# A change to a kernel

A Trainium2 kernel in Tile. Each change is traced through the code before it is run; then its result is given, and at the end why.

## The inputs

From the reference program:

~~~python
D_MODEL = 1024
BATCH = 1
SEQ = 1024
DEPTH = 1
FOX_HEADS = 8
FOX_DIM = 64
FOX_W = FOX_HEADS * FOX_DIM
DSA_HEADS = 8
DSA_DIM = 64
DSA_W = DSA_HEADS * DSA_DIM
IDX_HEADS = 8
IDX_DIM = 64
TOPK_MAX = 256
D_FF = 2816
QB = 128
ALPHA = (2.0 * DEPTH) ** 0.25
BETA = (8.0 * DEPTH) ** -0.25
LN_EPS = 1e-5
NEG_INF = -1e30
IDX_SCALE = (IDX_HEADS ** -0.5) * (IDX_DIM ** -0.5)
IN_WIDTHS = (FOX_W, FOX_W, FOX_W, FOX_HEADS,
             DSA_W, DSA_W, DSA_W, IDX_HEADS * IDX_DIM, IDX_DIM, IDX_HEADS,
             D_MODEL, D_MODEL)
IN_SCALES = (1.0, 1.0, BETA, 1.0,
             1.0, 1.0, BETA, 1.0, 1.0, 1.0,
             1.0, 1.0)
N_IN = sum(IN_WIDTHS)
kernel_name = "fox_dsa_gated_hybrid_deepnorm"
_drawn_inputs = setup_inputs
def setup_inputs(seed: int = 0) -> dict:
    key = jax.random.key(seed)
    keys = jax.random.split(key, 32)
    f32 = jnp.float32
    def nrm(k, shape, fan_in, scale=1.0):
        return jax.random.normal(k, shape, f32) * (scale * fan_in ** -0.5)
    x = jax.random.normal(keys[0], (BATCH, SEQ, D_MODEL), f32)
    in_keys = jax.random.split(keys[1], len(IN_WIDTHS))
    w_in = jnp.concatenate(
        [nrm(kk, (DEPTH, D_MODEL, w), D_MODEL, s)
         for kk, w, s in zip(in_keys, IN_WIDTHS, IN_SCALES)], axis=-1)
    b_forget = jax.random.uniform(keys[2], (DEPTH, FOX_HEADS), f32, 1.0, 6.0)
    w_branch_a = nrm(keys[3], (DEPTH, FOX_W, D_MODEL), FOX_W)
    w_branch_b = nrm(keys[4], (DEPTH, DSA_W, D_MODEL), DSA_W)
    w_out = nrm(keys[5], (DEPTH, D_MODEL, D_MODEL), D_MODEL, BETA)
    ln1_g = 1.0 + 0.02 * jax.random.normal(keys[6], (DEPTH, D_MODEL), f32)
    ln1_b = 0.02 * jax.random.normal(keys[7], (DEPTH, D_MODEL), f32)
    w_ffn_in = nrm(keys[8], (DEPTH, D_MODEL, 2 * D_FF), D_MODEL, BETA)
    w_ffn_out = nrm(keys[9], (DEPTH, D_FF, D_MODEL), D_FF, BETA)
    ln2_g = 1.0 + 0.02 * jax.random.normal(keys[10], (DEPTH, D_MODEL), f32)
    ln2_b = 0.02 * jax.random.normal(keys[11], (DEPTH, D_MODEL), f32)
    return {"x": x, "w_in": w_in, "b_forget": b_forget,
            "w_branch_a": w_branch_a, "w_branch_b": w_branch_b, "w_out": w_out,
            "ln1_g": ln1_g, "ln1_b": ln1_b,
            "w_ffn_in": w_ffn_in, "w_ffn_out": w_ffn_out,
            "ln2_g": ln2_g, "ln2_b": ln2_b}
def setup_inputs(seed=0):
    import zlib
    import numpy as np
    out = dict(_drawn_inputs(seed))
    spreads = {}
    factors = {'ln1_g': 2.732, 'ln1_b': 2.854, 'ln2_g': 2.926, 'ln2_b': 2.83}
    for name, (base, spread) in spreads.items():
        noise = np.random.default_rng([zlib.crc32(name.encode()), seed]).standard_normal(out[name].shape)
        drawn = base * np.exp(spread * noise) if base else spread * noise
        out[name] = __import__('jax').numpy.asarray(drawn.astype(out[name].dtype))
    for name, factor in factors.items():
        out[name] = (out[name] * factor).astype(out[name].dtype)
    return out
~~~

## The kernel

This version passes the check below.

~~~python
from contextlib import ExitStack
from itertools import chain
import concourse.bass as bass
import concourse.tile as tile
from concourse import mybir
from concourse._compat import with_exitstack
F32 = mybir.dt.float32
F32R = mybir.dt.float32r
BF = mybir.dt.bfloat16
I32 = mybir.dt.int32
AF = mybir.ActivationFunctionType
OP = mybir.AluOpType
AX = mybir.AxisListType
PS = bass.MemoryType.PSUM
DR = bass.MemoryType.DRAM
L = 1024
D = 1024
KT = 8
H = 8
NB = 8
FC = 22
ALPHA = 2.0 ** 0.25
LN_EPS = 1e-5
NEG = -1e30
SENT = -3e38
BIG = 2.0 ** 100
TOPK = 256
IDXT = 7
LAG = 2
W = (1, 1, 1, 1)
PW = 512
BIS = ((7, 6, 5),)
IDX_SCALE = (8 ** -0.5) * (64 ** -0.5)
NMM, NT = 2, 2
AHEAD, LASTC = 4, 6
NG = (1, 1, 2, 2, 2, 2, 2, 4)
ORDER = (3, 0, 2, 1)
PHB, PLB = 3, 3
A1 = (1, 2, 2, 2)
VD, LEAD, KSEL = 4, 5, 31
C_FQ, C_FK, C_FV, C_DQ, C_DK, C_DV, C_IQ, C_GA, C_GB, C_MISC = 0, 4, 8, 12, 16, 20, 24, 28, 36, 44
@with_exitstack
def trunk_kernel(ctx: ExitStack, tc: tile.TileContext, xT, xn, wt, wbr, wout, wfi, wfo,
                 lnp, bf, alq, alk, out):
    nc = tc.nc
    te, dve, act, pool, sp = nc.tensor, nc.vector, nc.scalar, nc.gpsimd, nc.sync
    def open_pool(name, bufs=1, **kw):
        s = ExitStack()
        p = s.enter_context(tc.tile_pool(name=name, bufs=bufs, reuse_waits="tile", **kw))
        return p, s
    cst, _c = open_pool("cst")
    ctx.enter_context(_c)
    dram, _d = open_pool("dram", space=DR)
    ctx.enter_context(_d)
    wp, _w = open_pool("wp")
    ctx.enter_context(_w)
    xm, _x = open_pool("xm")
    def f(ap):
        return ap.bitcast(F32)
    jp = wp.tile([128, 128], I32, name="jp", tag="wraw", bufs=2)
    pool.iota(jp, pattern=[[1, 128]], base=0, channel_multiplier=-1)
    identf = cst.tile([128, 128], F32, name="identf")
    dve.tensor_scalar(identf, jp, 0.0, None, op0=OP.is_equal)
    identb = cst.tile([128, 128], BF, name="identb")
    dve.tensor_copy(identb, identf)
    cmask = cst.tile([128, 128], BF, name="cmask")
    dve.tensor_scalar(cmask, jp, 0.0, NEG, op0=OP.is_gt, op1=OP.mult)
    sgn = cst.tile([128, 6, 8], F32, name="sgn")
    wab = cst.tile([128, 6, 8], F32, name="wab")
    epsb = cst.tile([128, 1], F32, name="epsb")
    dve.memset(epsb, LN_EPS)
    def load_w(src, hi=None, lo=None):
        raw = wp.tile([128, 1024], F32, name="wraw", tag="wraw", bufs=2)
        sp.dma_start(raw, src)
        if hi is None:
            hi = wp.tile([128, 1024], F32R, name="whi", tag="whi", bufs=2)
            lo = wp.tile([128, 1024], F32R, name="wlo", tag="wlo", bufs=2)
        act.activation(hi, raw, AF.Copy)
        pool.tensor_tensor(lo, raw, f(hi), op=OP.subtract)
        return hi, lo
    def mm3(ps, terms, first=True, last=True):
        n = len(terms)
        for i, (ah, al, bh, bl) in enumerate(terms):
            te.matmul(ps, ah, bh, start=(first and i == 0), stop=False)
            te.matmul(ps, al, bh, start=False, stop=False)
            te.matmul(ps, ah, bl, start=False, stop=(last and i == n - 1))
    XH = [xm.tile([128, KT, 512], F32R, name=f"xh{h}", tag="x", bufs=4) for h in range(2)]
    XL = [xm.tile([128, KT, 512], F32R, name=f"xl{h}", tag="x", bufs=4) for h in range(2)]
    def proj_half(ps, w, half, m=128, c0=0, n=512):
        hi, lo = w
        mm3(ps, [(hi[:, k * 128:k * 128 + m], lo[:, k * 128:k * 128 + m],
                  XH[half][:, k, c0:c0 + n], XL[half][:, k, c0:c0 + n]) for k in range(KT)])
    psA, _psA = open_pool("psA", space=PS)
    def ps_mm():
        return psA.tile([128, 512], F32, name="mm", tag="mm", bufs=NMM)
    def ps_s(nch):
        return psA.tile([128, nch, 512], F32, name="S", tag=f"S{nch}", bufs=1)
    odr = [dram.tile([4, 128, L], F32, name=f"odr{b}") for b in range(2)]
    gdr = [dram.tile([8, 128, L], F32, name=f"gdr{b}") for b in range(2)]
    mdr = dram.tile([8, 128, L], F32, name="mdr")
    fbd = dram.tile([H, 8, L], F32, name="fbd")
    ald = dram.tile([H, 2, L], F32, name="ald")
    alkd = dram.tile([2, L], F32, name="alkd")
    ydr = [dram.tile([128, D], F32, name=f"ydr{t}") for t in range(NB)]
    hdr = [dram.tile([2, 128, 512], F32, name=f"hdr{c}") for c in range(FC)]
    mk, _mk = open_pool("mk")
    SM = {i: mk.tile([128, 128 * (i + 1)], F32, name=f"sm{i}") for i in range(2, 8)}
    stk, _stk = open_pool("stk")
    idx, _idx = open_pool("idx")
    def load_raw(src):
        raw = wp.tile([128, 1024], F32, name="wraw", tag="wraw", bufs=2)
        sp.dma_start(raw, src)
        return raw
    def split_w(raw, eng):
        hi = wp.tile([128, 1024], F32R, name="whi", tag="whi", bufs=2)
        lo = wp.tile([128, 1024], F32R, name="wlo", tag="wlo", bufs=2)
        act.activation(hi, raw, AF.Copy)
        eng.tensor_tensor(lo, raw, f(hi), op=OP.subtract)
        return hi, lo
    rawm = load_raw(wt[C_MISC])
    for h in range(2):
        for k in range(KT):
            xr = idx.tile([128, 512], F32, name="xr", tag=("t4", "r")[k % 2], bufs=(4, 3)[k % 2])
            sp.dma_start(xr, xT[k][:, h * 512:h * 512 + 512])
            act.activation(XH[h][:, k, :], xr, AF.Copy)
            dve.tensor_tensor(XL[h][:, k, :], xr, f(XH[h][:, k, :]), op=OP.subtract)
            if h == 0 and k == 0:
                whm, wlm = split_w(rawm, dve)
        if h == 0:
            raw0 = load_raw(wt[C_IQ])
    ik1 = idx.tile([128, L], F32R, name="ik1")
    ik2 = idx.tile([128, L], F32R, name="ik2")
    iwT = idx.tile([8, L], F32, name="iwT", tag="t4", bufs=4)
    bft = cst.tile([128, 1], F32, name="bft")
    sp.dma_start(bft[32:40], bf)
    z = idx.tile([128, L], F32, name="z", tag="t4", bufs=4)
    for h in range(2):
        s = slice(h * 512, h * 512 + 512)
        ps = ps_mm()
        proj_half(ps, (whm, wlm), h)
        act.activation(ik1[64:128, s], ps[64:128], AF.Copy)
        dve.tensor_tensor(ik2[64:128, s], ps[64:128], f(ik1[64:128, s]), op=OP.subtract)
        act.activation(iwT[0:8, s], ps[0:8], AF.Copy, scale=IDX_SCALE)
        dve.tensor_scalar(z[32:40, s], ps[32:40], bft[32:40], None, op0=OP.add)
    sp.dma_start(f(ik1[0:64]), f(ik1[64:128]))
    sp.dma_start(f(ik2[0:64]), f(ik2[64:128]))
    pw = psA.tile([128, 6, 8], F32, name="pw", tag="T", bufs=NT)
    for b in range(6):
        te.transpose(pw[:, b, :], iwT[0:8, (b + 2) * 128:(b + 3) * 128], identf[0:8, 0:8])
    act.activation(wab, pw, AF.Abs)
    act.activation(sgn, pw, AF.Sign)
    R = slice(32, 40)
    def t4(name):
        return idx.tile([128, L], F32, name=name, tag="t4", bufs=4)
    e = t4("e")
    act.activation(e[R], z[R], AF.Abs)
    act.activation(e[R], e[R], AF.Exp, scale=-1.0)
    u = t4("u")
    dve.tensor_scalar(u[R], e[R], 1.0, None, op0=OP.add)
    ln = t4("ln")
    act.activation(ln[R], u[R], AF.Ln)
    dve.scalar_tensor_tensor(e[R], u[R], 1.0, e[R], op0=OP.subtract, op1=OP.subtract)
    act.activation(u[R], ln[R], AF.Exp, scale=-1.0)
    dve.tensor_tensor(e[R], e[R], u[R], op=OP.mult)
    dve.tensor_tensor(ln[R], ln[R], e[R], op=OP.subtract)
    dve.scalar_tensor_tensor(z[R], z[R], 0.0, ln[R], op0=OP.min, op1=OP.subtract)
    one = idx.tile([128, 128], F32, name="one")
    dve.memset(one, 1.0)
    cs = e
    for b in range(NB):
        s = slice(b * 128, b * 128 + 128)
        dve.tensor_tensor_scan(cs[R, s], one[R], z[R, s], 0.0, op0=OP.mult, op1=OP.add)
    tot = cst.tile([128, NB], F32, name="tot")
    off = cst.tile([128, NB], F32, name="off")
    dve.tensor_copy(tot[R], cs[R].rearrange("p (b t) -> p b t", b=NB)[:, :, 127])
    dve.tensor_tensor_scan(off[R], one[R, :NB], tot[R], 0.0, op0=OP.mult, op1=OP.add)
    dve.tensor_tensor(off[R], off[R], tot[R], op=OP.subtract)
    dve.tensor_tensor(cs[R].rearrange("p (b t) -> p b t", b=NB),
                      cs[R].rearrange("p (b t) -> p b t", b=NB),
                      off[R][:, :, None].to_broadcast([8, NB, 128]), op=OP.add)
    rr = [idx.tile([128, L], F32R, name=f"rr{i}", tag="t4", bufs=4) for i in range(2)]
    act.activation(rr[0][R], cs[R], AF.Copy)
    dve.tensor_tensor(rr[1][R], cs[R], f(rr[0][R]), op=OP.subtract)
    sp.dma_start(fbd[:, 0, :], f(rr[0][R]))
    sp.dma_start(fbd[:, 1, :], f(rr[1][R]))
    r2 = [idx.tile([128, L], F32R, name=f"r2{i}", tag="t4", bufs=4) for i in range(2)]
    for i in range(2):
        act.activation(r2[i][R], f(rr[i][R]), AF.Copy, scale=-1.0)
        sp.dma_start(fbd[:, 6 + i, :], f(r2[i][R]))
    on = idx.tile([128, L], F32R, name="on", tag="t4", bufs=4)
    act.activation(on[R], cs[R], AF.Copy, scale=0.0, bias=1.0)
    for r in (2, 3, 4, 5):
        sp.dma_start(fbd[:, r, :], f(on[R]))
    ar = idx.tile([128, L], F32, name="ar", tag="t4", bufs=4)
    sp.dma_start(ar[0:16], alq)
    sp.dma_start(ar[32:34], alk)
    arr = idx.tile([128, L], F32R, name="arr", tag="t4", bufs=4)
    act.activation(arr[0:16], ar[0:16], AF.Copy)
    act.activation(arr[32:34], ar[32:34], AF.Copy)
    sp.dma_start(ald.rearrange("h r t -> (h r) t"), f(arr[0:16]))
    sp.dma_start(alkd, f(arr[32:34]))
    for c in range(4):
        w = split_w(raw0, pool) if c == 0 else load_w(wt[C_IQ + c])
        iq = [idx.tile([128, 768], F32R, name="iq", tag="iq", bufs=4) for _ in range(2)]
        for q, (half, c0, n, d0) in enumerate(((0, 256, 256, 0), (1, 0, 512, 256))):
            ps = ps_mm()
            proj_half(ps[:, :n], w, half, c0=c0, n=n)
            for a in range(2):
                src = ps[a * 64:a * 64 + 64, :n]
                t = iq[a][:, d0:d0 + n]
                act.activation(t[0:64], src, AF.Copy)
                dve.tensor_tensor(t[64:128], src, f(t[0:64]), op=OP.subtract)
        for a in range(2):
            h = 2 * c + a
            for i in range(2, 8):
                n = 128 * (i + 1)
                nch = 1 if n <= 512 else 2
                m = n // nch
                if nch == 1 and i == 2:
                    S = [psA.tile([128, 512], F32, name="S", tag="O", bufs=1)]
                elif i == IDXT:
                    S = [psA.tile([128, 512], F32, name="S", tag="T", bufs=NT) for _ in range(2)]
                else:
                    S = [ps_s(nch)]
                lq = iq[a][:, (i - 2) * 128:(i - 1) * 128]
                r = idx.tile([128, L], F32, name="r", tag="r", bufs=3)
                rv = r[:, :n].rearrange("p (a b) -> p a b", a=nch)
                for x in range(nch):
                    o = S[x][:, :m] if len(S) == nch == 2 else (S[0][:, x, :m] if nch == 2 or i == 3 else S[0][:, :m])
                    te.matmul(o, lq, ik1[:, x * m:x * m + m], start=True, stop=False)
                    te.matmul(o, lq, ik2[:, x * m:x * m + m], start=False, stop=True)
                    if len(S) == nch:
                        act.activation(rv[:, x], o, AF.Relu, scale=wab[:, i - 2, h:h + 1])
                if len(S) < nch:
                    act.activation(rv, S[0][:, :, :m], AF.Relu, scale=wab[:, i - 2, h:h + 1])
                if h == 0:
                    dve.tensor_scalar(SM[i], r[:, :n], sgn[:, i - 2, h:h + 1], None, op0=OP.mult)
                else:
                    dve.scalar_tensor_tensor(SM[i], r[:, :n], sgn[:, i - 2, h:h + 1], SM[i],
                                             op0=OP.mult, op1=OP.add)
    for i in range(2, 8):
        dg = SM[i][:, i * 128:]
        pool.affine_select(dg, dg, pattern=[[-1, 128]], base=0, channel_multiplier=1,
                           compare_op=OP.is_ge, fill=NEG)
    _idx.close()
    def select_by_max(i):
        for _ in range(TOPK // 8):
            m8 = mk.tile([128, 8], F32, name="m8", tag="m8", bufs=2)
            dve.max(m8, SM[i])
            dve.match_replace(SM[i], m8, SM[i], SENT)
        dve.tensor_scalar(SM[i], SM[i], SENT, -BIG, op0=OP.not_equal, op1=OP.mult)
    def select_by_bisection(blocks, tag):
        nb = len(blocks)
        def st(n, dt=I32):
            return mk.tile([128, nb], dt, name=f"{n}{tag}")
        u, mp, nt, a, u1, v1, t = (st(n) for n in ("u", "mp", "nt", "a", "u1", "v1", "t"))
        s, thr, k = (st(n, F32) for n in ("s", "thr", "k"))
        for x, i in enumerate(blocks):
            dve.memset(thr[:, x:x + 1], float(2 * TOPK - 1 - 128 * (i + 1)))
        def count(bias):
            for x, i in enumerate(blocks):
                j = at.tile([128, L], BF, name="junk", tag="junk", bufs=1)
                act.activation(j[:, :128 * (i + 1)], SM[i], AF.Sign, bias=bias(x), accum_out=s[:, x:x + 1])
            dve.tensor_tensor(a, s, thr, op=OP.is_ge)
        count(lambda x: 0.0)
        dve.tensor_scalar(u, a, 31, None, op0=OP.logical_shift_left)
        dve.tensor_scalar(mp, a, 1, None, op0=OP.subtract)
        dve.tensor_scalar(mp, mp, 0x7FFFFFFF, None, op0=OP.bitwise_and)
        for b in range(30, -1, -1):
            dve.scalar_tensor_tensor(nt, u, 1 << b, mp, op0=OP.bitwise_or, op1=OP.bitwise_xor)
            count(lambda x: f(nt)[:, x:x + 1])
            dve.scalar_tensor_tensor(u, a, b, u, op0=OP.logical_shift_left, op1=OP.bitwise_or)
        dve.tensor_scalar(u1, u, 0xFFFF, None, op0=OP.bitwise_and)
        dve.tensor_scalar(u1, u1, 1, None, op0=OP.add)
        dve.tensor_scalar(t, u, 16, None, op0=OP.logical_shift_right)
        dve.tensor_scalar(v1, u1, 16, None, op0=OP.logical_shift_right)
        dve.tensor_tensor(t, t, v1, op=OP.add)
        dve.tensor_scalar(u1, u1, 0xFFFF, None, op0=OP.bitwise_and)
        dve.scalar_tensor_tensor(u1, t, 16, u1, op0=OP.logical_shift_left, op1=OP.bitwise_or)
        dve.tensor_scalar(mp, mp, -0x80000000, None, op0=OP.bitwise_xor)
        dve.tensor_tensor(v1, u1, mp, op=OP.bitwise_xor)
        for x, i in enumerate(blocks):
            j = at.tile([128, L], BF, name="junk", tag="junk", bufs=1)
            dve.tensor_scalar(j[:, :128 * (i + 1)], SM[i], f(v1)[:, x:x + 1], 0.0, op0=OP.is_ge, op1=OP.add,
                              accum_out=s[:, x:x + 1])
        dve.tensor_scalar(a, s, float(TOPK), None, op0=OP.is_ge)
        dve.tensor_scalar(a, a, 31, 31, op0=OP.logical_shift_left, op1=OP.arith_shift_right)
        dve.tensor_tensor(v1, u, u1, op=OP.bitwise_xor)
        dve.tensor_tensor(v1, v1, a, op=OP.bitwise_and)
        dve.tensor_tensor(v1, v1, u, op=OP.bitwise_xor)
        dve.tensor_tensor(v1, v1, mp, op=OP.bitwise_xor)
        dve.tensor_scalar(t, v1, 0x7FFFFFFF, None, op0=OP.bitwise_and)
        dve.tensor_scalar(k, f(t), 2.0 ** -126, None, op0=OP.is_ge)
        dve.tensor_tensor(k, k, f(v1), op=OP.mult)
        for x, i in enumerate(blocks):
            S, ki, ci = SM[i], k[:, x:x + 1], s[:, x:x + 1]
            j = at.tile([128, L], BF, name="junk", tag="junk", bufs=1)
            dve.tensor_scalar(j[:, :128 * (i + 1)], S, ki, 0.0, op0=OP.is_gt, op1=OP.add, accum_out=ci)
            dve.tensor_scalar(ci, ci, -1.0, float(TOPK), op0=OP.mult, op1=OP.add)
            for c in range(0, 128 * (i + 1), 512):
                m = min(512, 128 * (i + 1) - c)
                Sc = S[:, c:c + m]
                e = at.tile([128, 512], BF, name="e", tag="e")[:, :m]
                cum = at.tile([128, 512], F32, name="cum", tag="cum")[:, :m]
                dve.tensor_scalar(e, Sc, ki, None, op0=OP.is_equal)
                dve.tensor_tensor_scan(cum, e, e, 0.0, op0=OP.add, op1=OP.max)
                dve.scalar_tensor_tensor(e, cum, ci, e, op0=OP.is_le, op1=OP.mult)
                if c + m < 128 * (i + 1):
                    dve.tensor_tensor(ci, ci, cum[:, m - 1:m], op=OP.subtract)
                dve.scalar_tensor_tensor(Sc, Sc, ki, e, op0=OP.is_gt, op1=OP.add)
                dve.tensor_scalar(Sc, Sc, BIG, BIG, op0=OP.mult, op1=OP.subtract)
    at, _at = open_pool("at")
    def proj_steps(ps, w, half):
        hi, lo = w
        for k in range(KT):
            mm3(ps, [(hi[:, k * 128:k * 128 + 128], lo[:, k * 128:k * 128 + 128],
                      XH[half][:, k], XL[half][:, k])], k == 0, k == KT - 1)
            yield
    def gate(br, c):
        w = load_w(wt[(C_GA, C_GB)[br] + c])
        for h in range(2):
            ps = ps_mm()
            yield from proj_steps(ps, w, h)
            g = at.tile([128, 512], F32, name="g", tag="g", bufs=2)
            act.activation(g, ps, AF.Tanh, scale=0.5)
            sp.dma_start(gdr[br][c, :, h * 512:h * 512 + 512], g)
    def project(br, pr, made):
        qc, kc, vc = ((C_FQ, C_FK, C_FV), (C_DQ, C_DK, C_DV))[br]
        T = [[stk.tile([128, L], F32R, name=nm, tag=nm, bufs=3) for nm in ("Q1", "K1", "Q2", "K2")]
             for _ in range(2)]
        w = load_w(wt[qc + pr])
        for h in range(2):
            s = slice(h * 512, h * 512 + 512)
            ps = ps_mm()
            yield from proj_steps(ps, w, h)
            for a in range(2):
                Q1 = T[a][0]
                src = ps[a * 64:a * 64 + 64]
                act.activation(Q1[0:64, s], src, AF.Copy, scale=0.125)
                dve.scalar_tensor_tensor(Q1[64:128, s], src, 0.125, f(Q1[0:64, s]),
                                         op0=OP.mult, op1=OP.subtract)
        w = load_w(wt[kc + pr])
        for h in range(2):
            s = slice(h * 512, h * 512 + 512)
            ps = ps_mm()
            yield from proj_steps(ps, w, h)
            for a in range(2):
                K1, K2 = T[a][1], T[a][3]
                src = ps[a * 64:a * 64 + 64]
                act.activation(K1[0:64, s], src, AF.Copy)
                dve.tensor_tensor(K2[0:64, s], src, f(K1[0:64, s]), op=OP.subtract)
        for a in range(2):
            hd = 2 * pr + a
            Q1, K1, Q2, K2 = T[a]
            sp.dma_start(f(Q2[0:64]), f(Q1[0:64]))
            sp.dma_start(f(K1[64:128]), f(K1[0:64]))
            if br == 0:
                sp.dma_start(f(Q2[64:68]), fbd[hd, 0:4])
                sp.dma_start(f(K2[64:68]), fbd[hd, 4:8])
            else:
                sp.dma_start(f(Q2[64:66]), ald[hd])
                sp.dma_start(f(K2[64:66]), alkd)
        V = [at.tile([128, NB, 128], F32R, name="V", tag="V", bufs=3) for _ in range(2)]
        made += [t + [v] for t, v in zip(T, V)]
        w = load_w(wt[vc + pr])
        vT = []
        def turn_v(h):
            tv = ps_mm().rearrange("p (t c) -> p t c", t=4)
            for t in range(4):
                te.transpose(tv[:, t, :], vT[h][:, t * 128:t * 128 + 128], identf)
            for a in range(2):
                src = tv[:, :, a * 64:a * 64 + 64]
                hv = V[a][:, h * 4:h * 4 + 4, 0:64]
                act.activation(hv, src, AF.Copy)
                dve.tensor_tensor(V[a][:, h * 4:h * 4 + 4, 64:128], src, f(hv), op=OP.subtract)
        for h in range(2):
            ps = ps_mm()
            for k, _ in enumerate(proj_steps(ps, w, h)):
                if h and k == VD:
                    turn_v(0)
                yield
            vT.append(at.tile([128, 512], F32, name="vT", tag="g", bufs=2))
            act.activation(vT[h], ps, AF.Copy)
        late.append(lambda: turn_v(1))
    def weigh(br, G, P, Q1, K1, Q2, K2):
        nb = 4 if br == 0 else 2
        if True:
            for i in (2 * G, 2 * G + 1):
                n = 128 * (i + 1)
                nn = max(n, 256)
                nch = 1 if n <= 512 else 2
                m = nn // nch
                S = ps_s(nch)
                qs = slice(i * 128, i * 128 + 128)
                diag = br == 0 or i < 2
                d0 = i * 128 - (nch - 1) * m
                for x in range(nch):
                    ks = slice(x * m, x * m + m)
                    te.matmul(S[:, x, :m], Q1[:, qs], K1[:, ks], start=True, stop=False)
                    if diag and x == nch - 1:
                        te.matmul(S[:, x, d0:d0 + 128], identb, cmask, start=False, stop=False)
                    te.matmul(S[:, x, :m], Q2[:64 + nb, qs], K2[:64 + nb, ks], start=False, stop=True)
                m = n // nch
                Sv = S[:, :nch, :m]
                p = at.tile([128, L], F32, name="p", tag="p", bufs=4)[:, :n]
                pv = p.rearrange("p (a b) -> p a b", a=nch)
                st = at.tile([128, 4], F32, name="st", tag="st", bufs=6)
                if diag:
                    dve.tensor_reduce(st[:, 1:2], Sv, axis=AX.XY, op=OP.max, negate=True)
                    act.activation(pv, Sv, AF.Exp, bias=st[:, 1:2], accum_out=st[:, 2:3])
                else:
                    dve.tensor_tensor_reduce(pv, Sv, SM[i].rearrange("p (a b) -> p a b", a=nch), 1.0, SENT,
                                             op0=OP.add, op1=OP.max, accum_out=st[:, 0:1])
                    dve.tensor_scalar(st[:, 1:2], st[:, 0:1], -1.0, None, op0=OP.mult)
                    act.activation(p, p, AF.Exp, bias=st[:, 1:2], accum_out=st[:, 2:3])
                dve.reciprocal(st[:, 3:4], st[:, 2:3])
                for c in range(0, n, PW):
                    pc = p[:, c:min(n, c + PW)]
                    pool.tensor_scalar(pc, pc, st[:, 3:4], 1.0, op0=OP.mult, op1=OP.mult)
                P.append(p)
                yield
    def average(br, hd, G, P, V):
        if True:
            O = psA.tile([128, 256], F32, name="O", tag="O", bufs=1)
            def turn(y):
                T = psA.tile([128, 512], F32, name="T", tag="T", bufs=NT)
                ph = at.tile([128, 512], F32R, name="ph", tag="ph", bufs=PHB)
                pl = at.tile([128, 512], F32R, name="pl", tag="pl", bufs=PLB)
                last = y == G
                blocks = [(1, 0, 0), (2, 0, 1), (3, 1, 1)] if last else \
                    [(0, 0, 0), (1, 0, 1), (2, 1, 0), (3, 1, 1)]
                if last:
                    blocks = [(2, 0, 0), (3, 0, 1), (1, 1, 1)]
                    c = 128
                    pool.memset(f(ph[:, 0:128]), 0.0)
                    pool.memset(f(pl[:, 0:128]), 0.0)
                else:
                    c = 0
                for s, jj, qq in blocks:
                    j = 2 * y + jj
                    te.transpose(T[:, s * 128:s * 128 + 128], P[qq][:, j * 128:j * 128 + 128], identf)
                act.activation(ph[:, c:], T[:, c:], AF.Copy)
                dve.tensor_tensor(pl[:, c:], T[:, c:], f(ph[:, c:]), op=OP.subtract)
                return last, ph, pl
            def gather(y, last, ph, pl):
                for jj in range(2):
                    j = 2 * y + jj
                    r0 = ((1 - jj) if last else jj) * 256
                    te.matmul(O, V[:, j, :], ph[:, r0:r0 + 256], start=(j == 0), stop=False)
                    te.matmul(O, V[:, j, :], pl[:, r0:r0 + 256], start=False, stop=(last and jj == 1))
            ready = []
            for y in range(G + 1):
                ready.append(turn(y))
                yield
                if len(ready) > LAG:
                    gather(y - LAG, *ready.pop(0))
                    if y < G or ready:
                        yield
            while ready:
                gather(G + 1 - len(ready), *ready.pop(0))
                if ready:
                    yield
            o = at.tile([64, 256], F32, name="o", tag="o", bufs=3)
            act.activation(o, O[64:128], AF.Copy)
            dve.tensor_tensor(o, O[0:64], o, op=OP.add)
            r0 = (hd % 2) * 64
            sp.dma_start(odr[br][hd // 2, r0:r0 + 64, G * 256:G * 256 + 256], o)
            yield
    def branch(br, oh, ol, emit):
        for k in range(4):
            raw = bp.tile([128, L], F32, name="oraw", tag="oraw", bufs=2)
            sp.dma_start(raw, odr[br][k])
            act.activation(oh[k], raw, AF.Copy)
            dve.tensor_tensor(ol[k], raw, f(oh[k]), op=OP.subtract)
        for c in range(8):
            if c % 2 == 0:
                wh, wl = load_w(wbr[br, c // 2])
            b0 = (c % 2) * 512
            for h in range(2):
                s = slice(h * 512, h * 512 + 512)
                g = bp.tile([128, 512], F32, name="g", tag="g", bufs=4)
                sp.dma_start(g, gdr[br][c, :, s])
                ps = ps_b()
                mm3(ps, [(wh[:, b0 + k * 128:b0 + k * 128 + 128], wl[:, b0 + k * 128:b0 + k * 128 + 128],
                          oh[k][:, s], ol[k][:, s]) for k in range(4)])
                dve.scalar_tensor_tensor(g, g, 1.0, ps, op0=OP.add, op1=OP.mult)
                emit(c, h, g)
            if c % 2:
                k = br * 4 + c // 2
                load_w(wout[k * 128:k * 128 + 128], WOH[k], WOL[k])
    gates = [gate(br, c) for br in range(2) for c in range(8)]
    units = [[] for _ in range(8)]
    late = []
    def filler():
        count = 0
        for n in range(8):
            for g in [gates.pop(0) for _ in range(NG[n])] + \
                    ([project(*divmod(n + 1, 4), units[n + 1])] if n < 7 else []):
                for _ in g:
                    count += 1
                    if late and count >= VD:
                        late.pop()()
                    yield
                count = 0
        while late:
            late.pop()()
    total = [16 * g + (48 if n < 7 else 0) for n, g in enumerate(NG)]
    done = [0]
    def fill(work, upto):
        while done[0] < upto:
            done[0] += 1
            next(work, None)
    def scores(k, P):
        n, a, G = todo[k]
        return weigh(n // 4, G, P, *units[n][a][:4])
    todo = [(n, a, G) for n in range(8) for a in range(2) for G in ORDER]
    order = tc.manual_schedule(engines={te.engine})
    order.__enter__()
    for _ in project(0, 0, units[0]):
        pass
    work = filler()
    P = []
    for _ in scores(0, P):
        fill(work, done[0] + LEAD)
    lead = done[0]
    for k, (n, a, G) in enumerate(todo):
        Pn = []
        ahead = scores(k + 1, Pn) if k < 63 else iter(())
        back = average(n // 4, 2 * (n % 4) + a, G, P, units[n][a][4])
        nb = 2 * (G + 1)
        slots = [back] * nb
        slots.insert(A1[G], ahead)
        slots.insert(0, ahead)
        if k == KSEL:
            for blocks in BIS:
                select_by_bisection(blocks, blocks[0])
            for i in range(2, 8):
                if not any(i in blocks for blocks in BIS):
                    select_by_max(i)
        at0 = done[0]
        part = sum(W[g] for _, _, g in todo[8 * n:k + 1])
        goal = sum(total[:n]) + total[n] * part // (2 * sum(W)) + lead * (64 - k) // 64
        for x, g in enumerate(slots):
            next(g, None)
            fill(work, at0 + (goal - at0) * (x + 1) // len(slots))
        for g in (ahead, back):
            for _ in g:
                pass
        P = Pn
    for _ in work:
        pass
    order.__exit__(None, None, None)
    _at.close()
    _psA.close()
    psB, _psB = open_pool("psB", space=PS)
    def ps_b():
        return psB.tile([128, 512], F32, name="ob", tag="ob", bufs=6)
    _stk.close()
    _mk.close()
    bp, _bp = open_pool("bp")
    wo, _wo = open_pool("wo", side="right")
    WOH, WOL = [], []
    for k in range(KT):
        WOH.append(wo.tile([128, D], F32R, name=f"woh{k}"))
        WOL.append(wo.tile([128, D], F32R, name=f"wol{k}"))
    OA = [xm.tile([128, 4, L], F32R, name=f"oa{x}", tag="x", bufs=4) for x in range(2)]
    MH, ML = [], []
    for h in range(2):
        MH.append(xm.tile([128, KT, 512], F32R, name=f"mh{h}", tag="x", bufs=4))
        ML.append(xm.tile([128, KT, 512], F32R, name=f"ml{h}", tag="x", bufs=4))
    OB = [[bp.tile([128, L], F32R, name=f"ob{x}{k}") for k in range(4)] for x in range(2)]
    def emit_b(c, h, g):
        m = bp.tile([128, 512], F32, name="m", tag="m", bufs=2)
        sp.dma_start(m, mdr[c, :, h * 512:h * 512 + 512])
        dve.tensor_tensor(g, g, m, op=OP.add)
        act.activation(MH[h][:, c], g, AF.Copy, scale=0.5)
        dve.scalar_tensor_tensor(ML[h][:, c], g, 0.5, f(MH[h][:, c]), op0=OP.mult, op1=OP.subtract)
    branch(0, [OA[0][:, k] for k in range(4)], [OA[1][:, k] for k in range(4)],
           lambda c, h, g: sp.dma_start(mdr[c, :, h * 512:h * 512 + 512], g))
    branch(1, OB[0], OB[1], emit_b)
    _bp.close()
    order = tc.manual_schedule(engines={te.engine})
    order.__enter__()
    fin, _fin = open_pool("fin")
    Y = [fin.tile([128, D], F32, name=f"y{t}") for t in range(NB)]
    for t in range(NB):
        sp.dma_start(Y[t], xn[t * 128:t * 128 + 128])
    def ln_vec(pool_, i):
        v = pool_.tile([128, D], F32, name=f"ln{i}")
        sp.dma_start(v, lnp[i:i + 1].to_broadcast([128, D]))
        return v
    def add_half(y, ns, ps, bs, n):
        dve.scalar_tensor_tensor(y[:, ns], y[:, ns], ALPHA, ps, op0=OP.mult, op1=OP.add)
        dve.bn_stats(bs[:, n, :], y[:, ns])
    def layer_norm(pool_, y, bs, g, b, spread=False):
        mv = pool_.tile([128, 6], F32, name="mv", tag="mv", bufs=2)
        dve.bn_aggr(mv[:, 0:2], bs)
        act.activation(mv[:, 2:3], mv[:, 1:2], AF.Sqrt, bias=epsb)
        dve.reciprocal(mv[:, 3:4], mv[:, 2:3])
        dve.tensor_scalar(mv[:, 4:5], mv[:, 1:2], LN_EPS, mv[:, 3:4], op0=OP.add, op1=OP.mult)
        dve.scalar_tensor_tensor(mv[:, 5:6], mv[:, 4:5], -0.5, mv[:, 3:4], op0=OP.mult, op1=OP.mult)
        dve.scalar_tensor_tensor(mv[:, 4:5], mv[:, 5:6], 1.5, mv[:, 3:4], op0=OP.add, op1=OP.mult)
        for n in range(2):
            ns = slice(n * 512, n * 512 + 512)
            dve.scalar_tensor_tensor(y[:, ns], y[:, ns], mv[:, 0:1], g[:, ns], op0=OP.subtract, op1=OP.mult)
            if spread:
                act.activation(y[:, ns], y[:, ns], AF.Copy, scale=mv[:, 4:5])
                pool.tensor_tensor(y[:, ns], y[:, ns], b[:, ns], op=OP.add)
            else:
                dve.scalar_tensor_tensor(y[:, ns], y[:, ns], mv[:, 4:5], b[:, ns], op0=OP.mult, op1=OP.add)
            yield ns
    def turn_x1(t):
        out = []
        for q in range(2):
            tp = psB.tile([128, 4, 128], F32, name="tp", tag="tp", bufs=2)
            for k in range(4):
                te.transpose(tp[:, k, :], Y[t][:, (q * 4 + k) * 128:(q * 4 + k) * 128 + 128], identf)
            out.append(tp)
        return out
    x0h = xm.tile([128, KT, 512], F32R, name="x0h", tag="x", bufs=4)
    x0l = xm.tile([128, KT, 512], F32R, name="x0l", tag="x", bufs=4)
    x1h = xm.tile([128, KT, 512], F32R, name="x1h", tag="x", bufs=4)
    x1l = xm.tile([128, KT, 512], F32R, name="x1l", tag="x", bufs=4)
    B11, B21 = ((x0h[:, q * 4:q * 4 + 4], x0l[:, q * 4:q * 4 + 4]) for q in range(2))
    B22, T1 = ((x1h[:, q * 4:q * 4 + 4], x1l[:, q * 4:q * 4 + 4]) for q in range(2))
    def first_half(t):
        s = slice(t * 128, t * 128 + 128)
        for tp, (h, l) in zip(turn_x1(t), (B11, B21)):
            act.activation(h[:, :, s], tp, AF.Copy)
            dve.tensor_tensor(l[:, :, s], tp, f(h[:, :, s]), op=OP.subtract)
    g1, b1 = ln_vec(fin, 0), ln_vec(fin, 1)
    for t in range(NB):
        half, c0 = divmod(t * 128, 512)
        bs = fin.tile([128, 2, 6], F32, name="bs", tag="bs", bufs=2)
        for n in range(2):
            ns = slice(n * 512, n * 512 + 512)
            ps = ps_b()
            mm3(ps, [(MH[half][:, k, c0:c0 + 128], ML[half][:, k, c0:c0 + 128],
                      WOH[k][:, ns], WOL[k][:, ns]) for k in range(KT)])
            add_half(Y[t], ns, ps, bs, n)
        for _ in layer_norm(fin, Y[t], bs, g1, b1):
            pass
        sp.dma_start(ydr[t], Y[t])
        if t >= 4:
            first_half(t - 4)
    _wo.close()
    ffr, _ffr = open_pool("ffr", side="right")
    T2, T3, T4 = ([ffr.tile([128, 4, 512], F32R, name=f"{n}{x}") for x in "hl"] for n in ("t2", "t3", "t4"))
    def second_half(t):
        s = slice(t * 128, t * 128 + 128)
        (b11h, b11l), (b21h, b21l), (b22h, b22l), (t1h, t1l), (t2h, t2l), (t3h, t3l), (t4h, t4l) = \
            ((h[:, :, s], l[:, :, s]) for h, l in (B11, B21, B22, T1, T2, T3, T4))
        b12, b22 = turn_x1(4 + t)
        ra, rb = (fin.tile([128, 2, 4, 128], F32, name=n, tag=n) for n in (f"y{t % 2 * 2}", f"y{t % 2 * 2 + 1}"))
        r1, r2, r3, r4 = ra[:, 0], ra[:, 1], rb[:, 0], rb[:, 1]
        dve.tensor_tensor(r1, b12, f(b11h), op=OP.subtract)
        act.activation(b22h, b22, AF.Copy)
        dve.tensor_tensor(r1, r1, f(b11l), op=OP.subtract)
        dve.tensor_tensor(r2, b22, r1, op=OP.subtract)
        dve.tensor_tensor(b22l, b22, f(b22h), op=OP.subtract)
        dve.tensor_tensor(r3, r2, f(b11h), op=OP.subtract)
        pool.tensor_tensor(r4, f(b21h), r2, op=OP.subtract)
        act.activation(t1h, r1, AF.Copy)
        act.activation(t2h, r2, AF.Copy)
        dve.tensor_tensor(r3, r3, f(b11l), op=OP.subtract)
        pool.tensor_tensor(r4, r4, f(b21l), op=OP.add)
        dve.tensor_tensor(t1l, r1, f(t1h), op=OP.subtract)
        act.activation(t3h, r3, AF.Copy)
        dve.tensor_tensor(t2l, r2, f(t2h), op=OP.subtract)
        act.activation(t4h, r4, AF.Copy)
        pool.tensor_tensor(t3l, r3, f(t3h), op=OP.subtract)
        pool.tensor_tensor(t4l, r4, f(t4h), op=OP.subtract)
    ring = [(wp, "whi", 2), (wp, "wlo", 2), (wp, "whi", 2), (wp, "wlo", 2)] + [(ffr, "ws", 3)] * 3
    def slot():
        at_ = ring.pop(0)
        ring.append(at_)
        return at_[0].tile([128, 2, 512], F32R, name="w", tag=at_[1], bufs=at_[2])
    def split(s, raw):
        act.activation(s[:, 0], raw, AF.Copy)
        pool.tensor_tensor(s[:, 1], raw, f(s[:, 0]), op=OP.subtract)
    def product(ps, w, x, first=True, last=True):
        mm3(ps, [(w[:, 0, k * 128:k * 128 + 128], w[:, 1, k * 128:k * 128 + 128], x[0][:, k], x[1][:, k])
                 for k in range(4)], first, last)
    def c11(bank, w, between=None):
        ps = bank()
        product(ps, w[0], B11)
        u = ffr.tile([128, 2, 512], F32, name="u", tag="u", bufs=AHEAD)
        act.activation(u[:, 0], ps, AF.Copy)
        if between:
            between()
        ps = bank()
        product(ps, w[1], B21)
        dve.tensor_tensor(u[:, 1], ps, u[:, 0], op=OP.add)
        act.activation(u[:, 1], u[:, 1], AF.Silu)
        return u
    ahead = []
    turns = [lambda t=t: second_half(t) for t in range(4)]
    turns.pop(0)()
    for c in range(AHEAD):
        raw = load_raw(wfi[c])
        w = [slot(), slot()]
        split(w[0], raw[:, 0:512])
        split(w[1], raw[:, 512:1024])
        ahead.append(c11(ps_b, w, turns.pop(0) if c % 2 == 0 else None))
        if c % 2 and turns:
            turns.pop(0)()
    for turn in turns:
        turn()
    _fin.close()
    _psB.close()
    psC, _psC = open_pool("psC", space=PS)
    def ps_c():
        return psC.tile([128, 512], F32, name="pb", tag="pb", bufs=8)
    ffl, _ffl = open_pool("ffl")
    ring[0:0] = [(ffl, "wt", 4)] * 4
    for c in range(FC):
        g = load_raw(wfi[c])
        up = ffl.tile([128, 1024], F32, name="wup", tag="wup", bufs=2)
        sp.dma_start(up, wfi[FC + c])
        g1_, g2_, u1_, u2_ = g[:, 0:512], g[:, 512:1024], up[:, 0:512], up[:, 512:1024]
        new = c >= len(ahead)
        a11, a12 = (slot(), slot()) if new else (None, None)
        s2, s3, s1, s4, a22 = (slot() for _ in range(5))
        r1, r2, r3, r4 = (ffl.tile([128, 512], F32, name="ss", tag="ss", bufs=4) for _ in range(4))
        dve.tensor_tensor(r1, u1_, u2_, op=OP.add)
        dve.tensor_tensor(r2, r1, g1_, op=OP.subtract)
        dve.tensor_tensor(r3, g1_, u1_, op=OP.subtract)
        dve.tensor_tensor(r4, g2_, r2, op=OP.subtract)
        if new:
            split(a11, g1_)
            split(a12, g2_)
        split(s2, r2)
        split(s3, r3)
        split(s1, r1)
        split(s4, r4)
        split(a22, u2_)
        u = c11(ps_c, (a11, a12)) if new else ahead[c]
        h = ffl.tile([128, 2, 512], F32, name="h", tag="h", bufs=2)
        U, sg, h0, h1 = u[:, 0], u[:, 1], h[:, 0], h[:, 1]
        def add(to, w, x, *more):
            ps = ps_c()
            product(ps, w, x)
            for o, i in ((to, to), *more) if to is not None else more:
                dve.tensor_tensor(o, ps, i, op=OP.add)
        add(U, s2, T2)
        add(None, s3, T3, (h0, U))
        add(None, s1, T1, (h1, h0), (U, U))
        add(U, s4, B22)
        act.activation(U, U, AF.Silu)
        add(h0, a22, T4)
        dve.tensor_tensor(h1, h1, U, op=OP.mult)
        dve.tensor_tensor(h0, h0, sg, op=OP.mult)
        sp.dma_start(hdr[c].rearrange("a p t -> p a t"), h)
    _ffl.close()
    _x.close()
    _ffr.close()
    _psC.close()
    fo, _fo = open_pool("fo")
    fe, _fe = open_pool("fe")
    fy, _fy = open_pool("fy", side="right")
    fring = [(fe, 3)] * 3 + [(fo, 5)] * 5
    psD, _psD = open_pool("psD", space=PS)
    V2 = []
    def down(half):
        acc = [[psD.tile([128, 512], F32, name="acc", tag="acc", bufs=8) for _ in range(2)] for _ in range(4)]
        tiles = []
        for c in range(FC):
            home, bufs = fring.pop(0)
            fring.append((home, bufs))
            oh, ol = (home.tile([128, D], F32R, name=n, tag=n, bufs=bufs) for n in ("foh", "fol"))
            load_w(wfo[c * 128:c * 128 + 128], oh, ol)
            hr = fe.tile([128, 512], F32, name="hr", tag="hr", bufs=3)
            sp.dma_start(hr, hdr[c][half])
            hh, hl = (home.tile([128, 512], F32R, name=n, tag=n, bufs=bufs) for n in ("hh", "hl"))
            act.activation(hh, hr, AF.Copy)
            dve.tensor_tensor(hl, hr, f(hh), op=OP.subtract)
            tiles.append((hh, hl, oh, ol))
            if c < FC - LASTC:
                for t in range(4):
                    step(acc, t, tiles[c:], c)
        if not V2:
            V2.extend((ln_vec(fy, 2), ln_vec(fy, 3)))
        for t in range(4):
            y = fy.tile([128, D], F32, name="y", tag="y", bufs=3)
            tt = half * 4 + t
            sp.dma_start(y, ydr[tt])
            bs = fy.tile([128, 2, 6], F32, name="bs", tag="bs", bufs=2)
            for n in range(2):
                step(acc, t, tiles[FC - LASTC:], FC - LASTC, (n,))
                add_half(y, slice(n * 512, n * 512 + 512), acc[t][n], bs, n)
            for ns in layer_norm(fy, y, bs, *V2, tt < 6):
                sp.dma_start(out[tt * 128:tt * 128 + 128, ns], y[:, ns])
    def step(acc, t, tiles, c, halves=(0, 1)):
        s = slice(t * 128, t * 128 + 128)
        for n in halves:
            ns = slice(n * 512, n * 512 + 512)
            mm3(acc[t][n], [(hh[:, s], hl[:, s], oh[:, ns], ol[:, ns]) for hh, hl, oh, ol in tiles],
                c == 0, c + len(tiles) == FC)
    down(0)
    down(1)
    order.__exit__(None, None, None)
    _psD.close()
    _fe.close()
    _fo.close()
    _fy.close()
def _layout(i):
    import numpy as np
    def chunks(w):
        k, n = w.shape
        return w.reshape(k // 128, 128, n // 128, 128).transpose(2, 1, 0, 3)
    x = np.asarray(i["x"])[0]
    w = np.asarray(i["w_in"])[0]
    misc = np.zeros((1024, 128), w.dtype)
    misc[:, 0:8] = w[:, 3656:3664]
    misc[:, 32:40] = w[:, 1536:1544]
    misc[:, 64:128] = w[:, 3592:3656]
    tr = np.concatenate([w[:, 0:1536], w[:, 1544:3080], w[:, 3080:3592], w[:, 3664:5712], misc], axis=1)
    wt = chunks(tr).reshape(-1, 128, 1024)
    wbr = np.stack([chunks(np.asarray(i[n])[0]) for n in ("w_branch_a", "w_branch_b")])
    wbr = wbr.reshape(2, 4, 2, 128, 512).transpose(0, 1, 3, 2, 4).reshape(2, 4, 128, 1024)
    wfi = chunks(np.asarray(i["w_ffn_in"])[0]).reshape(-1, 128, 1024)
    lnp = np.stack([np.asarray(i[n])[0] for n in ("ln1_g", "ln1_b", "ln2_g", "ln2_b")])
    t = np.arange(1024, dtype=np.float32)
    alq = np.zeros((16, 1024), np.float32)
    for h in range(8):
        alq[2 * h] = -(2.0 ** -(h + 1)) * t
        alq[2 * h + 1] = 2.0 ** -(h + 1)
    alk = np.stack([np.ones(1024, np.float32), t])
    return {"xT": x.T, "xn": x, "wt": wt, "wbr": wbr, "wout": np.asarray(i["w_out"])[0],
            "wfi": wfi, "wfo": np.asarray(i["w_ffn_out"])[0], "lnp": lnp,
            "bf": np.asarray(i["b_forget"]).reshape(8, 1), "alq": alq, "alk": alk}
def kernel(**inputs):
    import numpy as _np
    import concourse.bacc as _bacc
    import concourse.tile as _tile
    from concourse import mybir as _mybir
    from concourse.bass_utils import run_bass_kernel_spmd as _run
    nc = _bacc.Bacc("TRN2", target_bir_lowering=False, num_devices=1)
    arrays, args = {}, {}
    for name, a in _layout(inputs).items():
        a = _np.ascontiguousarray(a)
        arrays[f"in_{name}_dram"] = a
        args[name] = nc.dram_tensor(f"in_{name}_dram", a.shape, _mybir.dt.from_np(a.dtype),
                                    kind="ExternalInput").ap()
    args["xT"] = args["xT"].rearrange("(k p) t -> k p t", p=128)
    o = nc.dram_tensor("out_0_dram", (1024, 1024), _mybir.dt.float32, kind="ExternalOutput").ap()
    with _tile.TileContext(nc) as tc:
        trunk_kernel(tc, **args, out=o)
    r = _run(nc, [arrays], core_ids=[0])
    return r.results[0]["out_0_dram"].reshape(1, 1024, 1024)
~~~

## The check

Each version is built for the chip and then run in the instruction-level simulator with its race detector on. The run must end, and the outputs must be finite and agree with the reference within bounds. A version can fail by a data race, a semaphore race, a deadlock, NaN or inf, wrong values, a read of memory that it has not written, or a refusal by the build. The simulator fills memory that was never written with NaN and refuses most reads of bytes that still belong to an earlier tile. Tile gives a tile its slot at its first write; tiles of one tag take their slots in the order in which the code first writes them, while other ready work may be reordered; a deadlock over slots is found when the kernel is built.

## Change 1, to the kernel above

~~~diff
--- before.py
+++ after.py
@@ -32,7 +32,7 @@
 BIS = ((7, 6, 5),)
 IDX_SCALE = (8 ** -0.5) * (64 ** -0.5)
 NMM, NT = 2, 2
-AHEAD, LASTC = 4, 6
+AHEAD, LASTC = 2, 6
 NG = (1, 1, 2, 2, 2, 2, 2, 4)
 ORDER = (3, 0, 2, 1)
 PHB, PLB = 3, 3
@@ -554,7 +554,7 @@
     _psA.close()
     psB, _psB = open_pool("psB", space=PS)
     def ps_b():
-        return psB.tile([128, 512], F32, name="ob", tag="ob", bufs=6)
+        return psB.tile([128, 512], F32, name="ob", tag="ob", bufs=4)
     _stk.close()
     _mk.close()
     bp, _bp = open_pool("bp")
@@ -609,14 +609,12 @@
             else:
                 dve.scalar_tensor_tensor(y[:, ns], y[:, ns], mv[:, 4:5], b[:, ns], op0=OP.mult, op1=OP.add)
             yield ns
-    def turn_x1(t):
-        out = []
-        for q in range(2):
-            tp = psB.tile([128, 4, 128], F32, name="tp", tag="tp", bufs=2)
-            for k in range(4):
-                te.transpose(tp[:, k, :], Y[t][:, (q * 4 + k) * 128:(q * 4 + k) * 128 + 128], identf)
-            out.append(tp)
-        return out
+    def turn(src, h, l):
+        tp = psB.tile([128, 4, 128], F32, name="tp", tag="tp", bufs=4)
+        for k in range(4):
+            te.transpose(tp[:, k, :], src[:, k * 128:k * 128 + 128], identf)
+        act.activation(h, tp, AF.Copy)
+        dve.tensor_tensor(l, tp, f(h), op=OP.subtract)
     x0h = xm.tile([128, KT, 512], F32R, name="x0h", tag="x", bufs=4)
     x0l = xm.tile([128, KT, 512], F32R, name="x0l", tag="x", bufs=4)
     x1h = xm.tile([128, KT, 512], F32R, name="x1h", tag="x", bufs=4)
@@ -625,10 +623,20 @@
     B22, T1 = ((x1h[:, q * 4:q * 4 + 4], x1l[:, q * 4:q * 4 + 4]) for q in range(2))
     def first_half(t):
         s = slice(t * 128, t * 128 + 128)
-        for tp, (h, l) in zip(turn_x1(t), (B11, B21)):
-            act.activation(h[:, :, s], tp, AF.Copy)
-            dve.tensor_tensor(l[:, :, s], tp, f(h[:, :, s]), op=OP.subtract)
+        for q, (h, l) in enumerate((B11, B21)):
+            turn(Y[t][:, q * 512:q * 512 + 512], h[:, :, s], l[:, :, s])
+    def sums(t, eng):
+        a, b = slice(0, 512), slice(512, 1024)
+        y, z = Y[t], Y[t + 4]
+        r = fin.tile([128, 512], F32, name="r2", tag="r2", bufs=4)
+        eng.tensor_tensor(y[:, a], z[:, a], y[:, a], op=OP.subtract)
+        eng.tensor_tensor(r, z[:, b], y[:, a], op=OP.subtract)
+        eng.tensor_tensor(z[:, a], z[:, b], z[:, a], op=OP.subtract)
+        eng.tensor_tensor(y[:, b], y[:, b], r, op=OP.subtract)
+        return [(r, T2), (z[:, a], T3), (y[:, a], T1), (z[:, b], B22), (y[:, b], T4)]
     g1, b1 = ln_vec(fin, 0), ln_vec(fin, 1)
+    T2, T3, T4 = [], [], []
+    made = []
     for t in range(NB):
         half, c0 = divmod(t * 128, 512)
         bs = fin.tile([128, 2, 6], F32, name="bs", tag="bs", bufs=2)
@@ -643,34 +651,17 @@
         sp.dma_start(ydr[t], Y[t])
         if t >= 4:
             first_half(t - 4)
+            made.append(sums(t - 4, pool if t < 7 else dve))
     _wo.close()
     ffr, _ffr = open_pool("ffr", side="right")
-    T2, T3, T4 = ([ffr.tile([128, 4, 512], F32R, name=f"{n}{x}") for x in "hl"] for n in ("t2", "t3", "t4"))
-    def second_half(t):
-        s = slice(t * 128, t * 128 + 128)
-        (b11h, b11l), (b21h, b21l), (b22h, b22l), (t1h, t1l), (t2h, t2l), (t3h, t3l), (t4h, t4l) = \
-            ((h[:, :, s], l[:, :, s]) for h, l in (B11, B21, B22, T1, T2, T3, T4))
-        b12, b22 = turn_x1(4 + t)
-        ra, rb = (fin.tile([128, 2, 4, 128], F32, name=n, tag=n) for n in (f"y{t % 2 * 2}", f"y{t % 2 * 2 + 1}"))
-        r1, r2, r3, r4 = ra[:, 0], ra[:, 1], rb[:, 0], rb[:, 1]
-        dve.tensor_tensor(r1, b12, f(b11h), op=OP.subtract)
-        act.activation(b22h, b22, AF.Copy)
-        dve.tensor_tensor(r1, r1, f(b11l), op=OP.subtract)
-        dve.tensor_tensor(r2, b22, r1, op=OP.subtract)
-        dve.tensor_tensor(b22l, b22, f(b22h), op=OP.subtract)
-        dve.tensor_tensor(r3, r2, f(b11h), op=OP.subtract)
-        pool.tensor_tensor(r4, f(b21h), r2, op=OP.subtract)
-        act.activation(t1h, r1, AF.Copy)
-        act.activation(t2h, r2, AF.Copy)
-        dve.tensor_tensor(r3, r3, f(b11l), op=OP.subtract)
-        pool.tensor_tensor(r4, r4, f(b21l), op=OP.add)
-        dve.tensor_tensor(t1l, r1, f(t1h), op=OP.subtract)
-        act.activation(t3h, r3, AF.Copy)
-        dve.tensor_tensor(t2l, r2, f(t2h), op=OP.subtract)
-        act.activation(t4h, r4, AF.Copy)
-        pool.tensor_tensor(t3l, r3, f(t3h), op=OP.subtract)
-        pool.tensor_tensor(t4l, r4, f(t4h), op=OP.subtract)
-    ring = [(wp, "whi", 2), (wp, "wlo", 2), (wp, "whi", 2), (wp, "wlo", 2)] + [(ffr, "ws", 3)] * 3
+    for T, n in ((T2, "t2"), (T3, "t3"), (T4, "t4")):
+        T += [ffr.tile([128, 4, 512], F32R, name=f"{n}{x}") for x in "hl"]
+    turns = [(src, [v[:, :, t * 128:t * 128 + 128] for v in T]) for t, m in enumerate(made) for src, T in m]
+    def some_turns(n):
+        for src, (h, l) in turns[:n]:
+            turn(src, h, l)
+        del turns[:n]
+    ring = [(wp, "whi", 2), (wp, "wlo", 2), (wp, "whi", 2), (wp, "wlo", 2)] + [(ffr, "ws", 2)] * 2
     def slot():
         at_ = ring.pop(0)
         ring.append(at_)
@@ -694,18 +685,14 @@
         act.activation(u[:, 1], u[:, 1], AF.Silu)
         return u
     ahead = []
-    turns = [lambda t=t: second_half(t) for t in range(4)]
-    turns.pop(0)()
+    some_turns(4)
     for c in range(AHEAD):
         raw = load_raw(wfi[c])
         w = [slot(), slot()]
         split(w[0], raw[:, 0:512])
         split(w[1], raw[:, 512:1024])
-        ahead.append(c11(ps_b, w, turns.pop(0) if c % 2 == 0 else None))
-        if c % 2 and turns:
-            turns.pop(0)()
-    for turn in turns:
-        turn()
+        ahead.append(c11(ps_b, w, lambda: some_turns(4)))
+        some_turns(4)
     _fin.close()
     _psB.close()
     psC, _psC = open_pool("psC", space=PS)
@@ -750,7 +737,7 @@
         add(h0, a22, T4)
         dve.tensor_tensor(h1, h1, U, op=OP.mult)
         dve.tensor_tensor(h0, h0, sg, op=OP.mult)
-        sp.dma_start(hdr[c].rearrange("a p t -> p a t"), h)
+        (sp if c < FC - 2 else act).dma_start(hdr[c].rearrange("a p t -> p a t"), h)
     _ffl.close()
     _x.close()
     _ffr.close()
@@ -758,20 +745,20 @@
     fo, _fo = open_pool("fo")
     fe, _fe = open_pool("fe")
     fy, _fy = open_pool("fy", side="right")
-    fring = [(fe, 3)] * 3 + [(fo, 5)] * 5
+    fring = [(fe, n) for n in range(3)] + [(fo, n) for n in range(3, 8)]
     psD, _psD = open_pool("psD", space=PS)
     V2 = []
     def down(half):
         acc = [[psD.tile([128, 512], F32, name="acc", tag="acc", bufs=8) for _ in range(2)] for _ in range(4)]
         tiles = []
         for c in range(FC):
-            home, bufs = fring.pop(0)
-            fring.append((home, bufs))
-            oh, ol = (home.tile([128, D], F32R, name=n, tag=n, bufs=bufs) for n in ("foh", "fol"))
+            home, n = fring.pop(0)
+            fring.append((home, n))
+            oh, ol = (home.tile([128, D], F32R, name=f"{v}{n}") for v in ("foh", "fol"))
+            hh, hl = (home.tile([128, 512], F32R, name=f"{v}{n}") for v in ("hh", "hl"))
             load_w(wfo[c * 128:c * 128 + 128], oh, ol)
             hr = fe.tile([128, 512], F32, name="hr", tag="hr", bufs=3)
             sp.dma_start(hr, hdr[c][half])
-            hh, hl = (home.tile([128, 512], F32R, name=n, tag=n, bufs=bufs) for n in ("hh", "hl"))
             act.activation(hh, hr, AF.Copy)
             dve.tensor_tensor(hl, hr, f(hh), op=OP.subtract)
             tiles.append((hh, hl, oh, ol))
~~~

### Trace

1. The hunks, in order.
 - `AHEAD` goes 4 → 2: the number of precomputed gate chunks and the `bufs` of tag `u`.
 - Tag `ob` goes 6 → 4 PSUM banks.
 - `turn_x1` becomes `turn(src, h, l)`, with tag `tp` going 2 → 4 banks and evacuation inside.
 - `first_half` calls `turn`. The new `sums` forms Winograd sums in place in `Y`, plus a new tag `r2` (4 × [128,512] F32). `T2, T3, T4` begin as empty lists.
 - The LN1 loop calls `sums`, on pool for t<7 and on dve for t=7.
 - `second_half` goes. The lists are filled from `ffr`, and a flat `turns` list with `some_turns` appears. `ws` goes 3 → 2.
 - The ahead loop is rewritten around `some_turns`.
 - The `hdr` store moves to the act queue for c = 20, 21.
 - `fring` names one tile set per index, with no `tag` and the pool's default `bufs=1`. The `hh, hl` calls move up.

2. Algebra. Does `sums` give the operands that `second_half` gave? With y = Y[t] = (B11, B21) and z = Y[t+4] = (B12, B22), the old code has r1 = B12−B11, r2 = B22−r1, r3 = r2−B11 and r4 = B21−r2.
 Substituting, r3 = B22−B12+B11−B11 = B22−B12.
 New: `y[:, a]` = B12−B11, which goes to T1. `r` = B22−T1, to T2. `z[:, a]` = B22−B12, to T3. `y[:, b]` = B21−r, to T4. `z[:, b]`, untouched, goes to B22.
 The targets in the return list match. The differences are now taken directly in fp32, without going through h and l parts, so no precision is lost.

3. Overwriting `Y`. Who still needs the old bytes? `sp.dma_start(ydr[t], Y[t])` reads Y[t] for LN2's residual, and `first_half(t - 4)` transposes Y[t-4].
 At t=4, the code writes ydr[4], transposes Y[0], then sums(0) writes Y[0] and the low half of Y[4]. ydr[0] was issued at t=0.
 At t=7 the pair is Y[3], Y[7], on dve. All these reads precede the writes in the code, so Tile's write-after-read dependencies hold the writes, the DMA read included.
 Inside `sums`, `r` reads the new `y[:, a]`, `z[:, a]` is replaced after its only read, and `y[:, b]` reads `r`. The pool chain stays on the same partitions, and Tile adds the waits between its steps. Outputs alias an input exactly, element for element, so no shifted overlap exists.

4. Engine legality. `eng.tensor_tensor` on pool has only SBUF operands, so the no-PSUM rule for GpSimd holds. `turn` reads `tp` with act and dve only. dve `l = tp - f(h)` has one PSUM input and one SBUF input, within the limit of one PSUM tensor input in the Trainium skill's PSUM page. All start at partition 0.

5. PSUM. `ob` 4 + `tp` 4 = 8 banks, each tile 2 KiB. That is exactly the eight banks. psB closes before psC opens with 8.

6. SBUF at the fullest point, LN1. cst: 512+256+256+192+192+4×32 = 1536. wp: 6×4096 = 24576. xm: 65536. wo: 65536. fin: Y 32768, ln 8192, bs 128, mv 64, r2 8192 = 49344. Sum 206528 bytes, against about 212992 usable.
 The earlier `bp` stage, with 53248 in fin's place, is larger and is unchanged.
 After `_wo.close()`, ffr is 6×8192 + 2×4096 (ws) + 2×4096 (u) = 65536, the same sum again. With ffl (16384+8192+8192+8192 = 40960) instead of fin it is 198144. Space closes.

7. Names. Is `T += [...]` in the loop lost? `T2` is a list, so `+=` extends it in place, and `made` holds the same object, so `for v in T` finds two tiles. T1 and B22 are tuples from x1h and x1l.
 `turn` inside `average` and `T` inside `project` are local to those functions. `made` in `project` is a parameter.
 `turns` is built after the lists are filled.

8. Turn counts. 4 blocks × 5 = 20. `some_turns(4)` once, then per c one inside `between` and one after: 4 + 2×8 = 20. Each T2, T3, T4, T1 and B22 column block t = 0..3 is therefore written before `product` reads it.
 `c11` in the ahead loop reads only B11 and B21, finished in LN1. Nothing is left unwritten.

9. Deadlock over `tp` and `x`. te runs in code order. Turn k waits for turn k−4's act copy and dve subtract, which depend on earlier te work. T2 and T3 writes wait for wo's space, last read by t=7's matmuls, earlier on te.
 For tag `x`, x0h and x0l are first written at t=4 after MH[0] and ML[0] end at t=3. x1h and x1l are first written by the third turn, after MH[1] and ML[1] end at t=7. The first-write order is x0h, x0l, x1h, x1l. No cycle.

10. The weight ring. It starts as whi, wlo, whi, wlo, ws, ws. The ahead loop takes four, leaving ws, ws, whi, wlo, whi, wlo. Four wt go in front: 10 entries, whose per-tag counts 4, 2, 2, 2 equal the bufs.
 A chunk takes 5 (c = 0, 1) or 7. Does any chunk need a slot of its own? 7 < 10, so allocation k waits on k−10, from an earlier chunk. The splits write in the order a11, a12, s2, s3, s1, s4, a22, the order in which te consumes them. Even a strict code order makes progress.

11. Tag `u` with 2 buffers. c=2's `u` takes ahead[0]'s slot, whose last readers are the dve multiplies of c=0. c=3 takes ahead[1]'s. Chunk c waits on c−2, all earlier in the code. For c=21 the predecessor is c=19. Closed.

12. The act store. `act.dma_start(hdr[c]...)` for c = 20, 21 is a plain copy on HWDGE, allowed from act. The reader is `sp.dma_start(hr, hdr[c][half])`, on another queue. The Trainium skill's DMA page says neither engine nor queue orders two DMAs; only the completion semaphore does. `hdr[c]` is a Tile DRAM tile, so the read after write gets that wait. The later reuse of `h`'s bytes after `_ffl.close()` is likewise held by Tile's release.

13. The `down` tiles. Does `name=f"{v}{n}"` without a tag share one slot across repeats? In the old code, `fin.tile(..., name=f"y{t}")` had no tag and `second_half` used tag `y0`..`y3`. If those did not share, fin would grow by 16384 to 57536, and 91648+57536+77824 = 227008 would exceed the limit, yet that kernel passed. So the tag defaults to the name.
 Bytes: fe 3×12288 + 6144, fo 5×12288, the same as before.

14. Reuse in `down`. Chunk number g uses index g mod 8. Chunks 16..21 are held until the end of half 0 and occupy indices 0..5, freed by chunks 8..13, already stepped. Half 1 begins with g=22 and 23 on indices 6 and 7, freed by 14 and 15. g=24 waits for chunk 16, whose last matmul is earlier on te. The moved `hh, hl` calls allocate only at first write. Python's later `for n in range(2)` in `down` reassigns `n` only after the chunk loop. No cycle.

15. Weighing. No step found a fault. The riskiest new access is the in-place overwrite of `Y[t]` and `Y[t+4]` while the `ydr` DMA and the `first_half` transposes read the old values. It closes because `sp.dma_start(ydr[t], Y[t])` and `first_half(t - 4)` come before `made.append(sums(...))`, giving Tile the dependency. The version is expected to pass.

Verdict before the run: it passes the check (chance of passing: 90 in 100).

### Result

The version passed the check.

## Why change 1 passed

A near version read memory that it had not written, or went out of bounds:

~~~text
RuntimeError: Attempt to read data for sbuf tensor t3h_9796 (id: 1390) accessed memory that's potentially conflicting with
  - woh2_8402 (line 564, id: 1240)
~~~

From that version to this one:

~~~diff
--- before.py
+++ after.py
@@ -693,5 +693,5 @@
         split(w[1], raw[:, 512:1024])
         ahead.append(c11(ps_b, w, lambda: some_turns(4)))
-        some_turns(4 if c < AHEAD - 1 else 0)
+        some_turns(4)
     _fin.close()
     _psB.close()
~~~

The place that the near version broke was the fixed count of queued transposes. `turns` holds 4 blocks × 5 = 20 entries, in the order T2, T3, T1, B22, T4 per block. The passing code drains 4 before the loop and 8 in each of two passes (`between` and the closing `some_turns(4)`), 20 in all, before `product` reads these operands.

The near version's `some_turns(4 if c < AHEAD - 1 else 0)` drains 4 + 8 + 4 = 16. Entries 16 to 19 are the last block's T3, T1, B22 and T4, so columns 384 to 511 of those tiles never get written. T2 is complete, so `add(U, s2, T2)` is sound; the next, `add(None, s3, T3, (h0, U))`, reads T3's missing columns. The message names `t3h`, whose bytes there still belong to `woh2`, a tile of the closed `wo` pool. It does not name the reading instruction; that one is likely.

The rule is the check's, seen in the message: most reads of bytes that still belong to an earlier tile are refused until the new tile writes them. Code order supplies the write; Tile's dependencies order only accesses that exist.

On a chip. No chip run of this version is shown, and a pass in the simulator leaves that open.

The trace in hindsight. The forecast was right. Step 8 decided it: "4 + 2×8 = 20" against 20 queued turns, which is exactly the count the near version breaks. Recounted, the SBUF sums 206528 and 198144, the eight PSUM banks, the ten-entry ring and the mod-8 reuse in `down` agree with the code. Two statements were false, without harm to the verdict. Step 6 calls LN1 "the fullest point", but the `bp` stage, which it then calls larger, comes to 210432 bytes, still under about 212,800. Step 3 says `z[:, a]` is replaced "after its only read", but the instruction that replaces it reads it too, element for element. Step 13 inferred that an untagged tile shares by name from the old version's space total; the pass fits that. The pass also settles, for the simulator, the doubts over overwriting `Y` in place, the act-queue `hdr` store and slot deadlock.

To carry over. When a change drains a prebuilt list of writes in fixed-size batches spread over a loop, count the batches over every trip, the last included, against the list's length, and check that the list is empty before the first reader.
